# A change to a kernel

A Trainium2 kernel in Tile for eight cores. Each change is traced through the code before it is run; then its result is given, and at the end why.

## The inputs

From the reference program:

~~~python
D_MODEL = 1024
BATCH = 1
SEQ = 1024
DEPTH = 1
MIX_WIDTH = D_MODEL
ATTN_WIDTH = MIX_WIDTH // 2
POOL_WIDTH = MIX_WIDTH - ATTN_WIDTH
HEAD_DIM = 64
N_HEADS = ATTN_WIDTH // HEAD_DIM
POOL_WINDOWS = (2, 4, 8, 16)
N_POOL_GROUPS = len(POOL_WINDOWS)
POOL_GROUP = POOL_WIDTH // N_POOL_GROUPS
D_FF = 4 * D_MODEL
PLE_DIM = 256
Q_BLOCK = 128
LN_EPS = 1e-5
RMS_EPS = 1e-6
DN_ALPHA = float((2 * DEPTH) ** 0.25)
DN_BETA = float((8 * DEPTH) ** -0.25)
PROJ_WIDTH = 3 * ATTN_WIDTH + POOL_WIDTH
kernel_name = "hymba_stickbreak_pool_deepnorm"
_first_inputs = setup_float32
_narrow_inputs = setup_float32
~~~

The reference program's inputs, by name, type and shape, before any split over the cores:

~~~text
x: bfloat16 [1, 1024, 1024]
p: bfloat16 [1, 1, 1024, 256]
emb_ln_g: bfloat16 [1024]
emb_ln_b: bfloat16 [1024]
w_in: bfloat16 [1, 1024, 2048]
attn_out_g: bfloat16 [1, 512]
w_pool: bfloat16 [1, 4, 128, 128]
pool_scale: bfloat16 [1, 512]
w_out: bfloat16 [1, 1024, 1024]
ln1_g: bfloat16 [1, 1024]
ln1_b: bfloat16 [1, 1024]
w_up: bfloat16 [1, 1024, 4096]
w_down: bfloat16 [1, 4096, 1024]
ln2_g: bfloat16 [1, 1024]
ln2_b: bfloat16 [1, 1024]
w_ple: bfloat16 [1, 256, 1024]
w_ple_gate: bfloat16 [1, 1024, 1024]
ln3_g: bfloat16 [1, 1024]
ln3_b: bfloat16 [1, 1024]
~~~

## The kernel

This version passes the check below.

~~~python
import concourse.bass as bass
from concourse import mybir
from concourse.libnrt import PhysicalAddress, logical_to_physical_core_id
from concourse.replica_groups import get_dma_mask_from_physical
BF = mybir.dt.bfloat16
F32 = mybir.dt.float32
AF = mybir.ActivationFunctionType
OP = mybir.AluOpType
ALPHA = float(2 ** 0.25)
LN_EPS = 1e-5
RMS_EPS = 1e-6
CORES = [list(range(8))]
ROW = ("core_a", "core_b", "hbm")
def input_shard_spec():
    return {"p": (None, None, ROW, None)}
def kernel(tc, ins, outs):
    nc = tc.nc
    out = outs[0]
    pid = nc.partition_id()
    x = ins["x"][0]
    w_in = ins["w_in"][0]
    w_out = ins["w_out"][0]
    w_up = ins["w_up"][0]
    w_down = ins["w_down"][0]
    w_gate = ins["w_ple_gate"][0]
    w_ple = ins["w_ple"][0]
    cp = tc.alloc_tile_pool(name="const", bufs=1)
    wp = tc.alloc_tile_pool(name="weights", bufs=1)
    sp = tc.alloc_tile_pool(name="work", bufs=1)
    ap = tc.alloc_tile_pool(name="attn", bufs=1)
    nsm, ntp = [4], [2]
    pp = tc.alloc_tile_pool(name="psum", bufs=1, space=bass.MemoryType.PSUM)
    def big():
        return pp.tile([128, 1024], F32, name="big", tag="big", bufs=1)
    def tps():
        return pp.tile([128, 8, 128], BF, name="tps", tag="tps", bufs=ntp[0])
    def small():
        return pp.tile([128, 512], F32, name="sm", tag="sm", bufs=nsm[0])
    def halves():
        return [pp.tile([128, 512], F32, name="half", tag="half", bufs=4) for _ in range(2)]
    PARTS = ((0, 512), (512, 768), (768, 1024))
    def row_parts():
        return [pp.tile([128, 512], F32, name="half", tag="half", bufs=4)[:, 0:b - a] for a, b in PARTS]
    ET = mybir.EngineType
    ms = tc.manual_schedule(engines={ET.PE, ET.Activation, ET.DVE, ET.Pool, ET.SP})
    ms.__enter__()
    warm = cp.tile([128, 512], BF, name="warm")
    nc.vector.memset(warm[:], 0.0)
    dum = cp.tile([128, 1], F32, name="dum")
    nc.scalar.activation(dum[:], warm[:, 0:1], AF.Sigmoid)
    BC = ["emb_ln_g", "emb_ln_b", "ln1_g", "ln1_b", "ln2_g", "ln2_b", "ln3_g", "ln3_b"]
    vrow = cp.tile([128, 3, 1024], BF, name="vrow")
    for i in range(3):
        nc.vector.memset(vrow[:, i].bitcast(F32), 0.0)
    cnt = ap.tile([128, 128], F32, name="cnt", bufs=1)
    nc.gpsimd.iota(cnt[:], pattern=[[1, 128]], base=1, channel_multiplier=0, allow_small_or_imprecise_dtypes=True)
    band = ap.tile([128, 3, 128], BF, name="band")
    ident = cp.tile([128, 128], BF, name="ident")
    nc.gpsimd.memset(ident[:], 0.0)
    nc.gpsimd.affine_select(out=ident[:], in_=ident[:], pattern=[[-1, 128]], compare_op=OP.not_equal,
                            fill=1.0, base=0, channel_multiplier=1)
    inv = ap.tile([128, 128], F32, name="inv", bufs=1)
    nc.vector.reciprocal(out=inv[:], in_=cnt[:])
    dist = ap.tile([128, 128], F32, name="dist")
    nc.gpsimd.iota(dist[:], pattern=[[1, 128]], base=0, channel_multiplier=-1, allow_small_or_imprecise_dtypes=True)
    def rowload(eng, i):
        src = ins[BC[i]][:] if i < 2 else ins[BC[i]][0]
        eng.dma_start(out=vrow[i % 4 * 32:i % 4 * 32 + 1, i // 4], in_=src.unsqueeze(0))
    rowload(nc.gpsimd, 0)
    rowload(nc.gpsimd, 1)
    wtab = ap.tile([128, 4, 2], F32, name="wtab")
    for g, w in enumerate((2, 4, 8, 16)):
        nc.gpsimd.memset(wtab[:, g, 0:1], float(w))
        nc.gpsimd.memset(wtab[:, g, 1:2], 1.0 / w)
    win = ap.tile([128, 2], F32, name="win")
    nc.gpsimd.tensor_copy(out=win[:], in_=wtab[:, bass.ds(pid // 2, 1)].rearrange("p o c -> p (o c)"))
    mask = cp.tile([128, 128], BF, name="mask")
    nc.gpsimd.memset(mask[:], 0.0)
    nc.gpsimd.affine_select(out=mask[:], in_=mask[:], pattern=[[-1, 128]], compare_op=OP.is_gt,
                            fill=-1e30, base=0, channel_multiplier=1)
    neghalf = cp.tile([128, 8], F32, name="neghalf")
    nc.gpsimd.memset(neghalf[:], -0.5)
    ones = cp.tile([128, 128], BF, name="ones")
    nc.gpsimd.memset(ones[:], 1.0)
    negones = cp.tile([128, 128], BF, name="negones")
    nc.gpsimd.memset(negones[:], -1.0)
    epsc = cp.tile([128, 2], F32, name="epsc")
    nc.gpsimd.memset(epsc[:, 0:1], LN_EPS / ALPHA ** 2)
    nc.gpsimd.memset(epsc[:, 1:2], RMS_EPS)
    def rsqrt(dst, var, e):
        nc.scalar.activation(dst, var, AF.Sqrt, bias=epsc[:, e:e + 1])
        nc.vector.reciprocal(out=dst, in_=dst)
    def rsqrt_pool(dst, var, eps):
        nc.gpsimd.tensor_scalar(out=dst, in0=var, scalar1=eps, scalar2=None, op0=OP.add)
        return nc.gpsimd.tensor_tensor(out=dst, in0=dst, in1=neghalf[:, 0:dst.shape[1]], op=OP.pow)
    def rstd_of(mv, eps=LN_EPS / ALPHA ** 2):
        rstd = sp.tile([128, 1], F32, name="rstd", bufs=2)
        nc.vector.tensor_scalar(out=rstd[:], in0=mv[:, 1:2], scalar1=eps, scalar2=None, op0=OP.add)
        i = nc.gpsimd.tensor_tensor(out=rstd[:], in0=rstd[:], in1=neghalf[:, 0:1], op=OP.pow)
        return rstd, i
    xin = [ap.tile([128, 1024], BF, name="xin", bufs=8) for _ in range(8)]
    xr = x.rearrange("(t p) d -> p t d", p=128)
    wq = ap.tile([128, 8, 4, 64], BF, name="wq", tag="b", bufs=3)
    w_in_r = w_in.rearrange("(k p) (s h c) -> p k s h c", p=128, s=4, h=8)
    def wqload(eng, sec):
        eng.dma_start(out=wq[:, :, sec, :],
                      in_=w_in_r[:, :, sec, bass.ds(pid, 1), :].rearrange("p k h c -> p k (h c)"))
    nc.sync.dma_start(out=xin[0][:], in_=xr[:, 0])
    xown = sp.tile([128, 1024], BF, name="xown")
    nc.sync.dma_start(out=xown[:], in_=x[bass.ds(pid * 128, 128), :])
    wqload(nc.scalar, 0)
    wqload(nc.sync, 1)
    wqload(nc.scalar, 2)
    wqload(nc.sync, 3)
    nc.gpsimd.dma_start(out=vrow[0:1, 2, 0:512], in_=ins["attn_out_g"][0].unsqueeze(0))
    nc.gpsimd.dma_start(out=vrow[0:1, 2, 512:1024], in_=ins["pool_scale"][0].unsqueeze(0))
    for i in range(2, 4):
        rowload(nc.gpsimd, i)
    for t in range(1, 4):
        nc.sync.dma_start(out=xin[t][:], in_=xr[:, t])
    rowload(nc.sync, 6)
    def stats(src):
        st = sp.tile([128, 2, 6], F32, name="st", bufs=2)
        for h in range(2):
            nc.vector.bn_stats(out=st[:, h], in_=src[:, h * 512:(h + 1) * 512])
        mv = sp.tile([128, 2], F32, name="mv", bufs=2)
        nc.vector.bn_aggr(out=mv[:], in_=st[:])
        rstd, i = rstd_of(mv, LN_EPS)
        return mv, rstd, i
    def dep(a, b, why):
        tc.add_manual_dep(a.ins, b.ins.name,
                          mybir.DependencyInfo(mybir.DependencyClass.Sync, mybir.DependencyReason.DATA), reason=why)
    rstds = ap.tile([128, 8, 1], F32, name="rstds")
    with tc.collective(replica_groups=CORES, shared_outs=[rstds[:]], sems=1) as cc:
        (r,) = cc.sems
        mv0, rstd0, stat_i = stats(xown)
        n = cc.remote_dma_broadcast_einops(rstds[:], rstd0[:], remote_sem=r, repeat="R p f -> S p R f")
        cc.wait_inc(r, n, acquire=[rstds[:]])
    kT0 = ap.tile([128, 1024], BF, name="kT0")
    stat_i = nc.gpsimd.memset(kT0[64:128, :].bitcast(F32), 0.0)
    for i in range(4, 6):
        rowload(nc.gpsimd, i)
    for t in range(4, 8):
        i = nc.sync.dma_start(out=xin[t][:], in_=xr[:, t])
        if t == 5:
            dep(i, stat_i, "the statistics travel first")
    wpl = cp.tile([64, 8, 128], BF, name="wpl")
    nc.sync.dma_start(out=wpl[:], in_=ins["w_pool"][0].rearrange("g (h c) d -> c (g h) d", h=2))
    pown = sp.tile([128, 256], BF, name="pown")
    nc.sync.dma_start(out=pown[:], in_=ins["p"][0, 0])
    rowload(nc.sync, 7)
    wo = wp.tile([128, 8, 1024], BF, name="wo", tag="wo")
    wu = wp.tile([128, 8, 4096], BF, name="wu", tag="wu")
    wl = wp.tile([128, 2, 1024], BF, name="wl")
    chain = []
    def wload(dst, src):
        i = nc.sync.dma_start(out=dst, in_=src)
        if len(chain) >= 3:
            dep(i, chain[-3], "limit weight loads in flight")
        chain.append(i)
        return i
    bc = {}
    def bcast(i):
        bc[BC[i]] = cp.tile([128, 1024], BF, name="bc_" + BC[i])
        p = i % 4 * 32
        nc.gpsimd.partition_broadcast(bc[BC[i]][:], vrow[p:p + 1, i // 4])
    w_out_r = w_out.rearrange("(k p) n -> p k n", p=128)
    for k in (4, 6, 0, 2):
        wload(wo[:, k:k + 2], w_out_r[:, k:k + 2])
    wload(wl[:], w_ple.rearrange("(k p) n -> p k n", p=128))
    w_up_r = w_up.rearrange("(k p) n -> p k n", p=128)
    def upload(j):
        return wload(wu[:, :, j * 256:(j + 1) * 256], w_up_r[:, :, j * 256:(j + 1) * 256])
    for j in range(2):
        upload(j)
    for j in range(2, 9):
        upload(j)
    qkT = ap.tile([128, 1024], BF, name="qkT")
    bw = ap.tile([128, 3, 128], F32, name="bw")
    def bands_a():
        W, IW = win[:, 0:1], win[:, 1:2]
        nc.vector.tensor_scalar(out=bw[:, 0], in0=dist[:], scalar1=W, scalar2=IW, op0=OP.is_lt, op1=OP.mult)
        nc.vector.tensor_scalar(out=bw[:, 1], in0=dist[:], scalar1=128.0, scalar2=W, op0=OP.add, op1=OP.is_lt)
        nc.vector.tensor_scalar(out=inv[:], in0=inv[:], scalar1=IW, scalar2=None, op0=OP.max)
        nc.vector.scalar_tensor_tensor(out=bw[:, 2], in0=dist[:], scalar=W, in1=inv[:], op0=OP.is_lt, op1=OP.mult)
    def bands_b():
        nc.vector.tensor_scalar(out=band[:, 1], in0=bw[:, 1], scalar1=win[:, 1:2], scalar2=None, op0=OP.mult)
        for m in (0, 2):
            nc.vector.scalar_tensor_tensor(out=bw[:, m], in0=dist[:], scalar=0.0, in1=bw[:, m], op0=OP.is_ge,
                                           op1=OP.mult)
        for m in (0, 2):
            nc.vector.tensor_tensor(out=band[:, m], in0=bw[:, m], in1=ident[:], op=OP.subtract)
    qkvu = ap.tile([128, 8, 256], BF, name="qkvu")
    send_d = ap.tile([64, 8, 128], BF, name="send_d")
    send_o = ap.tile([128, 8, 64], BF, name="send_o")
    oraw = ap.tile([128, 8, 64], F32, name="oraw")
    ss = ap.tile([128, 8], F32, name="ss")
    rr = ap.tile([128, 8], F32, name="rr")
    foldb = ap.tile([128, 256], F32, name="foldb")
    wqc = ap.tile([128, 8, 256], BF, name="wqc")
    xTs, ws, wTs = {}, {}, {}
    col = {}
    def vectors(blocks, np, copy=nc.vector.tensor_copy):
        for m in blocks:
            vps = tps()
            for k in range(8):
                nc.tensor.transpose(vps[:, k, 0:np], vrow[0:np, m, k * 128:(k + 1) * 128], ident[0:np, 0:np])
            n = np // 32
            vf = cp.tile([128, n, 8], F32, name="vT%d%d" % (m, n))
            copy(out=vf[:].rearrange("p n k -> p k n"),
                                  in_=vps[:, :, 0:np].rearrange("p k (n w) -> p k n w", w=32)[:, :, :, 0])
            for i in range(n):
                if m < 2:
                    col[BC[4 * m + i]] = vf[:, i]
                elif i == 0:
                    col["attn_out_g"], col["pool_scale"] = vf[:, i, 0:4], vf[:, i, 4:8]
    def warmup(n):
        wps = big()
        for i in range(n):
            nc.tensor.matmul(wps[:, 0:512], lhsT=warm[:, 0:128], rhs=warm[:], start=True, stop=True)
    def keep_warm(n):
        wps = small()
        for i in range(n):
            nc.tensor.matmul(wps[:], lhsT=warm[:, 0:128], rhs=warm[:], start=True, stop=True)
    def fold_in():
        gb = ap.tile([128, 2, 8, 128], BF, name="gb", tag="E", bufs=3)
        nc.scalar.copy(out=gb[:, 0], in_=col["emb_ln_g"].unsqueeze(2).to_broadcast([128, 8, 128]))
        nc.vector.tensor_copy(out=gb[:, 1], in_=col["emb_ln_b"].unsqueeze(2).to_broadcast([128, 8, 128]))
        fold = small()
        wqf = wq[:].rearrange("p k s c -> p k (s c)")
        for k in range(8):
            nc.tensor.matmul(fold[:, 0:256], lhsT=gb[:, 0, k], rhs=wqf[:, k], start=(k == 0), stop=(k == 7))
        foldm = ap.tile([128, 256], BF, name="foldm")
        nc.scalar.activation(foldm[:], fold[:, 0:256], AF.Copy, scale=1.0 / 1024)
        load_x(1)
        fold2 = small()
        for k in range(8):
            nc.tensor.matmul(fold2[:, 0:256], lhsT=gb[:, 1, k], rhs=wqf[:, k], start=(k == 0), stop=(k == 7))
        for k in range(8):
            nc.vector.tensor_scalar(out=wqc[:, k], in0=wqf[:, k], scalar1=col["emb_ln_g"][:, k:k + 1], scalar2=None,
                                    op0=OP.mult)
        for k in (0, 4):
            nc.vector.tensor_tensor(out=wqc[:, k:k + 4], in0=wqc[:, k:k + 4],
                                    in1=foldm[:].unsqueeze(1).to_broadcast([128, 4, 256]), op=OP.subtract)
        nc.scalar.copy(out=foldb[:], in_=fold2[:, 0:256])
        bands_a()
    def load_x(t):
        tp = tps()
        for k in range(8):
            nc.tensor.transpose(tp[:, k], xin[t][:, k * 128:(k + 1) * 128], ident[:])
        xTs[t] = ap.tile([128, 8, 128], BF, name="xTa", bufs=3)
        nc.scalar.copy(out=xTs[t][:], in_=tp[:])
    pqs = {}
    def project(t):
        pqs[t] = small()
        for k in range(8):
            nc.tensor.matmul(pqs[t][:, 0:256], lhsT=xTs[t][:, k], rhs=wqc[:, k], start=(k == 0), stop=(k == 7))
    def project_out(t):
        nc.vector.scalar_tensor_tensor(out=qkvu[:, t], in0=pqs[t][:, 0:256], scalar=rstds[:, t], in1=foldb[:],
                                       op0=OP.mult, op1=OP.add)
    def qk(t):
        tq = tps()
        nc.tensor.transpose(tq[:, 0], qkvu[:, t, 0:128], ident[:])
        nc.tensor.transpose(tq[:, 1], qkvu[:, t, 64:192], ident[:])
        cs = slice(t * 128, (t + 1) * 128)
        nc.vector.tensor_copy(out=qkT[:, cs], in_=tq[:, 0])
        nc.vector.tensor_copy(out=kT0[0:64, cs], in_=tq[0:64, 1])
    def pooldiff(t0):
        pd = small()
        for t in range(t0, t0 + 4):
            dst = pd[0:64, (t - t0) * 128:(t - t0 + 1) * 128]
            nc.tensor.matmul(dst, lhsT=qkvu[:, t, 192:256], rhs=band[:, 2 if t == 0 else 0], start=True,
                             stop=(t == 0))
            if t > 0:
                nc.tensor.matmul(dst, lhsT=qkvu[:, t - 1, 192:256], rhs=band[:, 1], start=False, stop=True)
        nc.scalar.copy(out=send_d[:, t0:t0 + 4].rearrange("p a b -> p (a b)"), in_=pd[0:64, :])
    def cuts(t, np):
        N = 128 * (t + 1)
        if np == 3:
            return N, [(640, 1024), (256, 640), (0, 256)]
        np = np or (1 if N <= 512 else 2)
        c = [N * i // np // 128 * 128 for i in range(np)] + [N]
        return N, [(c[i], c[i + 1]) for i in reversed(range(np))]
    bs = {}
    def scores(t, np=None):
        N, parts = cuts(t, np)
        z = big()
        for c0 in reversed(range(0, N, 512)):
            c1 = min(N, c0 + 512)
            nc.tensor.matmul(z[:, c0:c1], lhsT=qkT[:, t * 128:(t + 1) * 128], rhs=kT0[:, c0:c1], start=True,
                             stop=(c1 != N))
            if c1 == N:
                nc.tensor.matmul(z[:, N - 128:N], lhsT=ident[:], rhs=mask[:], start=False, stop=True)
        b = ap.tile([128, 1024], F32, name="b", bufs=3)
        for lo, hi in parts:
            nc.scalar.activation(b[:, lo:hi], z[:, lo:hi], AF.Sigmoid, scale=-0.125)
        bs[t] = b
    def weigh(t, np=None):
        N, parts = cuts(t, np)
        b = bs[t]
        E = ap.tile([128, 1025], F32, name="E", tag="E", bufs=3)
        w = ap.tile([128, 1024], BF, name="w", tag="w", bufs=4)
        nc.gpsimd.memset(E[:, N:N + 1], 1.0)
        for lo, hi in parts:
            rb = b[:, lo:hi][:, ::-1]
            nc.vector.tensor_tensor_scan(E[:, lo:hi][:, ::-1], rb, rb, 1.0 if hi == N else E[:, hi:hi + 1],
                                         OP.mult, OP.bypass)
            eng = nc.vector if np == 3 and lo == 0 else nc.gpsimd
            eng.tensor_tensor(out=w[:, lo:hi], in0=E[:, lo + 1:hi + 1], in1=E[:, lo:hi], op=OP.subtract)
        ws[t] = w
    def wtrans(t):
        wTs[t] = ap.tile([128, 8, 128], BF, name="wT", bufs=3)
        wpiece(0, t + 1, nc.scalar.copy, t)
    def wpiece(a, b, evac, t=7):
        if t not in wTs:
            wTs[t] = ap.tile([128, 8, 128], BF, name="wT", bufs=3)
        tw = tps()
        for kb in reversed(range(a, b)):
            nc.tensor.transpose(tw[:, kb], ws[t][:, kb * 128:(kb + 1) * 128], ident[:])
        evac(out=wTs[t][:, a:b], in_=tw[:, a:b])
    pos = {}
    def attend(t):
        po = pos[t] = small()
        for kb in reversed(range(t + 1)):
            nc.tensor.matmul(po[:, 0:64], lhsT=wTs[t][:, kb], rhs=qkvu[:, kb, 128:192], start=(kb == t),
                             stop=(kb == 0))
        if t < 6:
            attended(t)
    def attended(t):
        sq = ap.tile([128, 64], BF, name="sq", bufs=2)
        nc.scalar.activation(sq[:], pos[t][:, 0:64], AF.Square, scale=0.125, accum_out=ss[:, t:t + 1])
        if t < 7:
            nc.scalar.copy(out=oraw[:, t], in_=pos[t][:, 0:64])
    ple = sp.tile([128, 1024], BF, name="ple")
    pT = sp.tile([128, 2, 128], BF, name="pT")
    yT = sp.tile([128, 4, 128], BF, name="yT")
    scaled = sp.tile([128, 2, 4], F32, name="scaled")
    rcv_d = sp.tile([64, 8, 128], BF, name="rcv_d")
    rcv_o = sp.tile([128, 8, 64], BF, name="rcv_o")
    nx = sp.tile([128, 1024], BF, name="nx")
    res = sp.tile([128, 1024], BF, name="res")
    def affine(dst, nrm, g, b):
        nc.gpsimd.tensor_tensor(out=dst, in0=nrm, in1=bc[g][:], op=OP.mult)
        nc.gpsimd.tensor_tensor(out=dst, in0=dst, in1=bc[b][:], op=OP.add)
    warmup(9)
    load_x(0)
    vectors([0], 64)
    warmup(6)
    fold_in()
    for i in range(9):
        if i >= 7:
            keep_warm(2)
        if i < 8:
            project(i)
        if 0 <= i - 1 < 8:
            qk(i - 1)
        if i < 8:
            project_out(i)
        if i + 2 < 8:
            load_x(i + 2)
        if i >= 4:
            wtrans(i - 4)
        if i >= 5:
            attend(i - 5)
        if i >= 1:
            scores(i - 1, 3 if i == 8 else None)
        if i == 7:
            cx = tc.collective(replica_groups=CORES, shared_outs=[rcv_d[:], rcv_o[:]], sems=2)
            cc = cx.__enter__()
            rd, ro = cc.sems
            rsqrt_pool(rr[:, 0:2], ss[:, 0:2], RMS_EPS)
        if i >= 2:
            weigh(i - 2)
        if i in (7, 8):
            pooldiff((i - 7) * 4)
        if i == 0:
            bands_b()
        if i == 2:
            nc.vector.tensor_scalar(out=nx[:], in0=xown[:], scalar1=mv0[:, 0:1], scalar2=rstd0[:], op0=OP.subtract,
                                    op1=OP.mult)
        if i == 3:
            vectors([2], 32)
            for h, v in enumerate(("attn_out_g", "pool_scale")):
                nc.vector.tensor_scalar(out=scaled[:, h], in0=col[v], scalar1=1.0 / ALPHA, scalar2=None, op0=OP.mult)
        if i == 6:
            tpp = tps()
            for k in range(2):
                nc.tensor.transpose(tpp[:, k], pown[:, k * 128:(k + 1) * 128], ident[:])
            nc.scalar.copy(out=pT[:], in_=tpp[:, 0:2])
    wtrans(5)
    attend(4)
    weigh(7, 3)
    nd = cc.remote_dma_broadcast_einops(rcv_d[:], send_d[:], remote_sem=rd, rearrange="R p S f -> S p R f")
    gbc = big()
    for h in range(2):
        nc.tensor.matmul(gbc[:, h * 512:(h + 1) * 512], lhsT=ones[0:1, :], rhs=vrow[0:1, 0, h * 512:(h + 1) * 512],
                         start=True, stop=True)
    attend(5)
    wtrans(6)
    keep_warm(2)
    wpiece(5, 8, nc.scalar.copy)
    attend(6)
    rsqrt_pool(rr[:, 2:6], ss[:, 2:6], RMS_EPS)
    wpiece(2, 5, nc.scalar.copy)
    wpiece(0, 2, nc.vector.tensor_copy)
    attended(6)
    attend(7)
    attended(7)
    last_rr = rsqrt_pool(rr[:, 6:8], ss[:, 6:8], RMS_EPS)
    nc.vector.tensor_tensor(out=res[:], in0=nx[:], in1=gbc[:], op=OP.mult)
    nc.vector.tensor_tensor(out=send_o[:, 0:6], in0=oraw[:, 0:6],
                            in1=rr[:, 0:6].unsqueeze(2).to_broadcast([128, 6, 64]), op=OP.mult)
    nc.vector.tensor_scalar(out=send_o[:, 6], in0=oraw[:, 6], scalar1=rr[:, 6:7], scalar2=None, op0=OP.mult)
    nc.vector.tensor_scalar(out=send_o[:, 7], in0=pos[7][:, 0:64], scalar1=rr[:, 7:8], scalar2=None, op0=OP.mult)
    no = cc.remote_dma_broadcast_einops(rcv_o[:], send_o[:], remote_sem=ro, rearrange="R p S f -> S p R f")
    cc.wait_inc(rd, nd, acquire=[rcv_d[:]])
    cc.wait_inc(ro, no, acquire=[rcv_o[:]])
    cx.__exit__(None, None, None)
    pl = [small(), small()]
    for h in range(2):
        for k in range(2):
            nc.tensor.matmul(pl[h][:], lhsT=pT[:, k], rhs=wl[:, k, h * 512:(h + 1) * 512], start=(k == 0),
                             stop=(k == 1))
    py = small()
    for g in range(4):
        for h in range(2):
            nc.tensor.matmul(py[:, g * 128:(g + 1) * 128], lhsT=wpl[:, 2 * g + h], rhs=rcv_d[:, 2 * g + h],
                             start=(h == 0), stop=(h == 1))
    nc.scalar.activation(ple[:, 0:512], pl[0][:], AF.Copy, scale=1.0 / ALPHA)
    for g in range(4):
        nc.scalar.activation(yT[:, g], py[:, g * 128:(g + 1) * 128], AF.Copy, scale=scaled[:, 1, g:g + 1])
    nc.scalar.activation(ple[:, 512:1024], pl[1][:], AF.Copy, scale=1.0 / ALPHA)
    nc.scalar.activation(dum[:], epsc[:, 0:1], AF.Sqrt)
    dep(upload(9), last_rr, "the heads travel first")
    for j in range(10, 16):
        upload(j)
    ap.release()
    pp.release()
    nsm[0], ntp[0] = 1, 3
    pp = tc.alloc_tile_pool(name="psum2", bufs=1, space=bass.MemoryType.PSUM, reuse_waits="tile")
    dp = tc.alloc_tile_pool(name="wdown", bufs=1, reuse_waits="tile")
    wd = dp.tile([128, 32, 1024], BF, name="wd")
    wg = wp.tile([128, 8, 1024], BF, name="wg", tag="wo")
    w_down_r = w_down.rearrange("(k p) n -> p k n", p=128)
    for j in range(16):
        wload(wd[:, 2 * j:2 * j + 2], w_down_r[:, 2 * j:2 * j + 2])
    w_gate_r = w_gate.rearrange("(k p) n -> p k n", p=128)
    for k in range(0, 8, 2):
        wload(wg[:, k:k + 2], w_gate_r[:, k:k + 2])
    def ln(ps, g, b, meanwhile, table=None):
        st = sp.tile([128, 4, 6], F32, name="st4", bufs=2)
        raw = [dp.tile([128, 512], BF, name="nrm", tag="nrm", bufs=2) for _ in range(2)]
        dst = [raw[0][:], raw[1][:, 0:256], raw[1][:, 256:512]]
        for c in range(4):
            src = ps[0][:, c * 256:(c + 1) * 256] if c < 2 else ps[c - 1]
            nc.vector.bn_stats(out=st[:, c], in_=src)
        for c in range(2):
            nc.scalar.copy(dst[c], ps[c])
        mv = sp.tile([128, 2], F32, name="mv", bufs=2)
        nc.vector.bn_aggr(out=mv[:], in_=st[:])
        std = sp.tile([128, 1], F32, name="std", bufs=2)
        nc.scalar.activation(std[:], mv[:, 1:2], AF.Sqrt, bias=epsc[:, 0:1])
        meanwhile()
        nc.scalar.copy(dst[2], ps[2])
        minus = dp.tile([128, 128], BF, name="minus")
        nc.vector.tensor_scalar(out=minus[:], in0=negones[:], scalar1=mv[:, 0:1], scalar2=None, op0=OP.mult)
        rstd = sp.tile([128, 1], F32, name="rstd", bufs=2)
        nc.vector.reciprocal(out=rstd[:], in_=std[:])
        diag = dp.tile([128, 128], BF, name="diag")
        nc.vector.tensor_scalar(out=diag[:], in0=ident[:], scalar1=rstd[:], scalar2=None, op0=OP.mult)
        nmr = sp.tile([128, 1], F32, name="nmr", bufs=2)
        nc.vector.scalar_tensor_tensor(out=nmr[:], in0=mv[:, 0:1], scalar=-1.0, in1=rstd[:], op0=OP.mult,
                                       op1=OP.mult)
        if table is not None:
            nc.scalar.activation(dum[:], epsc[:, 0:1], table)
        xT = [dp.tile([128, 5, 128], BF, name="xTd"), dp.tile([128, 3, 128], BF, name="xTs")]
        tn = [pp.tile([128, 4, 128], F32, name="tps", tag="tps", bufs=ntp[0]) for _ in range(3)]
        at = [(0, 0), (0, 1), (1, 0), (1, 1), (1, 2), (2, 0), (2, 1), (2, 2)]
        for c, (i, n) in enumerate(at):
            nc.tensor.matmul(tn[i][:, n], lhsT=raw[c // 4][:, c % 4 * 128:(c % 4 + 1) * 128], rhs=diag[:],
                             start=True, stop=False)
            nc.tensor.matmul(tn[i][:, n], lhsT=minus[:], rhs=diag[:], start=False, stop=True)
        for c, (i, n) in enumerate(at):
            if c < 5:
                nc.vector.tensor_scalar(out=xT[0][:, c], in0=tn[i][:, n], scalar1=col[g][:, c:c + 1],
                                        scalar2=col[b][:, c:c + 1], op0=OP.mult, op1=OP.add)
            else:
                nc.scalar.activation(xT[1][:, c - 5], tn[i][:, n], AF.Identity, bias=col[b][:, c:c + 1],
                                     scale=col[g][:, c:c + 1])
        return (raw, rstd, nmr), [xT[c // 5][:, c % 5] for c in range(8)]
    def normed(rows, h, eng):
        raw, rstd, nmr = rows
        if eng is nc.scalar:
            nc.scalar.activation(raw[h][:], raw[h][:], AF.Identity, bias=nmr[:], scale=rstd[:])
        else:
            eng.tensor_scalar(out=raw[h][:], in0=raw[h][:], scalar1=rstd[:], scalar2=nmr[:], op0=OP.mult, op1=OP.add)
    KORDER = (0, 1, 2, 5, 3, 6, 4, 7)
    def new_res(nrm, g, b, engines):
        for h, eng in enumerate(engines):
            for v, op in ((g, OP.mult), (b, OP.add)):
                for q in (0, 256):
                    cs = slice(h * 512 + q, h * 512 + q + 256)
                    src = nrm[0][h][:, q:q + 256] if op == OP.mult else res[:, cs]
                    eng.tensor_tensor(out=res[:, cs], in0=src, in1=bc[v][:, cs], op=op)
    pm = row_parts()
    for ps, (a, b) in zip(pm, PARTS):
        nc.tensor.matmul(ps, lhsT=ones[32:33, :], rhs=vrow[32:33, 0, a:b], start=True, stop=False)
    for g in range(4):
        for ps, (a, b) in zip(pm, PARTS):
            nc.tensor.matmul(ps, lhsT=yT[:, g], rhs=wo[:, 4 + g, a:b], start=False, stop=False)
    to = tps()
    rof = rcv_o[:].rearrange("p r f -> p (r f)")
    for k in range(4):
        nc.tensor.transpose(to[:, k], rof[:, k * 128:(k + 1) * 128], ident[:])
    for ps, (a, b) in zip(pm, PARTS):
        nc.tensor.matmul(ps, lhsT=ident[:], rhs=res[:, a:b], start=False, stop=False)
    oT = sp.tile([128, 4, 128], BF, name="oT")
    for k in (0, 2):
        nc.vector.tensor_tensor(out=oT[:, k:k + 2], in0=to[:, k:k + 2],
                                in1=scaled[:, 0, k:k + 2].unsqueeze(2).to_broadcast([128, 2, 128]), op=OP.mult)
    for h, k in [(h, k) for k in range(2) for h in range(3)] + [(h, k) for h in range(3) for k in (2, 3)]:
        a, b = PARTS[h]
        nc.tensor.matmul(pm[h], lhsT=oT[:, k], rhs=wo[:, k, a:b], start=False, stop=(k == 3))
    def first_vectors():
        vectors([0, 1], 128, nc.scalar.copy)
        keep_warm(3)
    n1, x1T = ln(pm, "ln1_g", "ln1_b", first_vectors)
    for h in range(2):
        normed(n1, h, nc.scalar)
    hT = dp.tile([128, 32, 128], BF, name="hT")
    for j in range(4):
        ph = halves()
        order = [(f, k) for k in KORDER for f in range(8)] if j == 0 else [(f, k) for f in range(8) for k in range(8)]
        for f, k in order:
            ff = j * 8 + f
            nc.tensor.matmul(ph[f // 4][:, f % 4 * 128:(f % 4 + 1) * 128], lhsT=wu[:, k, ff * 128:(ff + 1) * 128],
                             rhs=x1T[k], start=(k == 0 and (j > 0 or f % 4 == 0)),
                             stop=(k == 7 and (j > 0 or f % 4 == 3)))
        for h in range(2):
            rl = dp.tile([128, 512], BF, name="rl", bufs=2)
            nc.scalar.activation(rl[:], ph[h][:], AF.Relu, scale=ALPHA ** -0.5)
            dst = hT[:, j * 8 + h * 4:j * 8 + h * 4 + 4].rearrange("p a b -> p (a b)")
            nc.vector.tensor_tensor(out=dst, in0=rl[:], in1=rl[:], op=OP.mult)
        if j == 0:
            for i in range(2, 8):
                bcast(i)
        if j == 3:
            new_res(n1, "ln1_g", "ln1_b", (nc.vector, nc.vector))
    every = wp.tile([128, 2, 8, 512], BF, name="every", tag="wu")
    nc.gpsimd.memset(every[:].rearrange("p h r f -> p (h r f)").bitcast(F32), 0.0)
    cx = tc.collective(replica_groups=CORES, shared_outs=[every[:]], sems=4)
    cc = cx.__enter__()
    pdn = row_parts()
    for h, k in [(h, k) for k in range(28) for h in range(3)] + [(h, k) for h in range(3) for k in range(28, 32)]:
        a, b = PARTS[h]
        nc.tensor.matmul(pdn[h], lhsT=hT[:, k], rhs=wd[:, k, a:b], start=(k == 0), stop=(k == 31))
        if k == 27:
            nc.tensor.matmul(pdn[h], lhsT=ident[:], rhs=res[:, a:b], start=False, stop=False)
    n2, x2T = ln(pdn, "ln2_g", "ln2_b", lambda: keep_warm(4), AF.Sigmoid)
    normed(n2, 0, nc.gpsimd)
    normed(n2, 1, nc.gpsimd)
    new_res(n2, "ln2_g", "ln2_b", (nc.vector, nc.gpsimd))
    r3 = dp.tile([128, 1024], BF, name="r")
    st = sp.tile([128, 5, 6], F32, name="st5")
    sg = dp.tile([128, 1024], BF, name="sg")
    PIECES = ((0, 256), (256, 512), (512, 768), (768, 896), (896, 1024))
    def gated(i):
        cs = slice(*PIECES[i])
        nc.vector.tensor_tensor(out=sg[:, cs], in0=sg[:, cs], in1=ple[:, cs], op=OP.mult)
    def added(i):
        cs = slice(*PIECES[i])
        nc.vector.tensor_tensor(out=r3[:, cs], in0=res[:, cs], in1=sg[:, cs], op=OP.add)
    def counted(i):
        nc.vector.bn_stats(out=st[:, i], in_=r3[:, slice(*PIECES[i])])
    def epsilon(i):
        nc.vector.tensor_scalar(out=st[:, i, 2:3], in0=st[:, i, 2:3], scalar1=1024 * LN_EPS / ALPHA ** 2,
                                scalar2=None, op0=OP.add)
    pgs = [pp.tile([128, 512], F32, name="half", tag="half", bufs=4) for _ in range(2)]
    order = [(i, k) for k in KORDER[:4] for i in range(2)] + [(i, k) for i in range(2) for k in KORDER[4:]]
    for i, k in order:
        lo, hi = PIECES[i]
        nc.tensor.matmul(pgs[i][:, 0:256], lhsT=x2T[k], rhs=wg[:, k, lo:hi], start=(k == 0), stop=(k == 7))
    for i, (lo, hi) in enumerate(PIECES):
        if i >= 2:
            pgs.append(pp.tile([128, 512], F32, name="half", tag="half", bufs=4))
            for k in range(8):
                nc.tensor.matmul(pgs[i][:, 0:hi - lo], lhsT=x2T[k], rhs=wg[:, k, lo:hi], start=(k == 0), stop=(k == 7))
        nc.scalar.activation(sg[:, lo:hi], pgs[i][:, 0:hi - lo], AF.Sigmoid)
    for step, i in ((gated, 0), (added, 0), (gated, 1), (counted, 0), (added, 1), (counted, 1), (gated, 2),
                    (gated, 3), (added, 2), (added, 3), (counted, 2), (gated, 4), (counted, 3), (added, 4),
                    (epsilon, 0), (counted, 4)):
        step(i)
    mv = sp.tile([128, 2], F32, name="mv", bufs=2)
    nc.vector.bn_aggr(out=mv[:], in_=st[:])
    rstd = sp.tile([128, 1], F32, name="rstd", bufs=2)
    nc.gpsimd.tensor_tensor(out=rstd[:], in0=mv[:, 1:2], in1=neghalf[:, 0:1], op=OP.pow)
    n3 = [dp.tile([128, 512], F32, name="n3f"), dp.tile([128, 512], BF, name="n3", tag="nrm", bufs=2)]
    y = [dp.tile([128, 512], BF, name="y", bufs=2) for _ in range(2)]
    nmr = sp.tile([128, 1], F32, name="nmr", bufs=2)
    nc.gpsimd.tensor_scalar(out=nmr[:], in0=mv[:, 0:1], scalar1=-1.0, scalar2=rstd[:], op0=OP.mult, op1=OP.mult)
    for c in (0, 256):
        cs = slice(c, c + 256)
        nc.vector.scalar_tensor_tensor(out=n3[0][:, cs], in0=r3[:, cs], scalar=mv[:, 0:1], in1=bc["ln3_g"][:, cs],
                                       op0=OP.subtract, op1=OP.mult)
        nc.vector.scalar_tensor_tensor(out=y[0][:, cs], in0=n3[0][:, cs], scalar=rstd[:], in1=bc["ln3_b"][:, cs],
                                       op0=OP.mult, op1=OP.add)
    for c in (0, 256):
        nc.scalar.activation(n3[1][:, c:c + 256], r3[:, 512 + c:768 + c], AF.Identity, bias=nmr[:], scale=rstd[:])
    for v, op in (("ln3_g", OP.mult), ("ln3_b", OP.add)):
        for c in (0, 256):
            src = n3[1] if op == OP.mult else y[1]
            nc.vector.tensor_tensor(out=y[1][:, c:c + 256], in0=src[:, c:c + 256], in1=bc[v][:, 512 + c:768 + c], op=op)
    ms.__exit__(None, None, None)
    SENT = ((0, 0, 256), (0, 256, 512), (1, 0, 256), (1, 256, 512))
    out_r = out[0].rearrange("(r p) (h f) -> p h r f", p=128, h=2)
    for arm in tc.SwitchCoreId([ET.Pool, ET.SP], n=128):
        rank = arm.logical % 8
        root = PhysicalAddress.from_phys(logical_to_physical_core_id(arm.logical - rank, 0))
        masks = [get_dma_mask_from_physical(logical_to_physical_core_id(arm.logical - rank + i, 0), root.phys)
                 for i in range(8)]
        if rank:
            for i, (h, a, b) in enumerate(SENT):
                cc.remote_dma(every[:, h, rank, a:b], y[h][:, a:b], remote_sem=cc.sems[i], pid=root.pnc,
                              routing_id=root.rid, dma_engine_mask=masks[rank])
        else:
            for h in range(2):
                nc.sync.dma_start(out=out_r[:, h, 0], in_=y[h][:])
            cc.wait_entry_barrier(synchronizes=[every[:]])
            for i, (h, a, b) in enumerate(SENT):
                cc.wait_inc(cc.sems[i], sum(bin(m).count("1") for m in masks[1:]), acquire=[every[:, h, :, a:b]])
            for h, a, b in SENT:
                nc.sync.dma_start(out=out_r[:, h, 1:8, a:b], in_=every[:, h, 1:8, a:b])
    cx.__exit__(None, None, None)
    for pool in (pp, dp, sp, wp, cp):
        pool.release()
~~~

## The check

Each version is built for the chip and then run in the instruction-level simulator with its race detector on. The run must end, and the outputs must be finite and agree with the reference within bounds. A version can fail by a data race, a semaphore race, a deadlock, NaN or inf, wrong values, a read of memory that it has not written, or a refusal by the build. The simulator fills memory that was never written with NaN and refuses most reads of bytes that still belong to an earlier tile. Tile gives a tile its slot at its first write; tiles of one tag take their slots in the order in which the code first writes them, while other ready work may be reordered; a deadlock over slots is found when the kernel is built.

## Change 1, to the kernel above

~~~diff
--- before.py
+++ after.py
@@ -173,7 +173,7 @@
         return wload(wu[:, :, j * 256:(j + 1) * 256], w_up_r[:, :, j * 256:(j + 1) * 256])
     for j in range(2):
         upload(j)
-    for j in range(2, 9):
+    for j in range(2, 8):
         upload(j)
     qkT = ap.tile([128, 1024], BF, name="qkT")
     bw = ap.tile([128, 3, 128], F32, name="bw")
@@ -193,6 +193,8 @@
     qkvu = ap.tile([128, 8, 256], BF, name="qkvu")
     send_d = ap.tile([64, 8, 128], BF, name="send_d")
     send_o = ap.tile([128, 8, 64], BF, name="send_o")
+    nc.gpsimd.memset(send_o[:, 6:8], 0.0)
+    send_l = ap.tile([128, 2, 64], BF, name="send_l")
     oraw = ap.tile([128, 8, 64], F32, name="oraw")
     ss = ap.tile([128, 8], F32, name="ss")
     rr = ap.tile([128, 8], F32, name="rr")
@@ -305,9 +307,10 @@
             rb = b[:, lo:hi][:, ::-1]
             nc.vector.tensor_tensor_scan(E[:, lo:hi][:, ::-1], rb, rb, 1.0 if hi == N else E[:, hi:hi + 1],
                                          OP.mult, OP.bypass)
-            eng = nc.vector if np == 3 and lo == 0 else nc.gpsimd
-            eng.tensor_tensor(out=w[:, lo:hi], in0=E[:, lo + 1:hi + 1], in1=E[:, lo:hi], op=OP.subtract)
+            eng = nc.vector if np == 3 and lo <= 256 else nc.gpsimd
+            last = eng.tensor_tensor(out=w[:, lo:hi], in0=E[:, lo + 1:hi + 1], in1=E[:, lo:hi], op=OP.subtract)
         ws[t] = w
+        return last
     def wtrans(t):
         wTs[t] = ap.tile([128, 8, 128], BF, name="wT", bufs=3)
         wpiece(0, t + 1, nc.scalar.copy, t)
@@ -333,10 +336,11 @@
             nc.scalar.copy(out=oraw[:, t], in_=pos[t][:, 0:64])
     ple = sp.tile([128, 1024], BF, name="ple")
     pT = sp.tile([128, 2, 128], BF, name="pT")
-    yT = sp.tile([128, 4, 128], BF, name="yT")
+    yT = [sp.tile([128, 2, 128], BF, name="yT", bufs=2) for _ in range(2)]
     scaled = sp.tile([128, 2, 4], F32, name="scaled")
     rcv_d = sp.tile([64, 8, 128], BF, name="rcv_d")
     rcv_o = sp.tile([128, 8, 64], BF, name="rcv_o")
+    rcv_l = sp.tile([128, 8, 64], BF, name="rcv_l")
     nx = sp.tile([128, 1024], BF, name="nx")
     res = sp.tile([128, 1024], BF, name="res")
     def affine(dst, nrm, g, b):
@@ -365,12 +369,12 @@
         if i >= 1:
             scores(i - 1, 3 if i == 8 else None)
         if i == 7:
-            cx = tc.collective(replica_groups=CORES, shared_outs=[rcv_d[:], rcv_o[:]], sems=2)
+            cx = tc.collective(replica_groups=CORES, shared_outs=[rcv_d[:], rcv_o[:], rcv_l[:]], sems=3)
             cc = cx.__enter__()
-            rd, ro = cc.sems
+            rd, ro, rl_sem = cc.sems
             rsqrt_pool(rr[:, 0:2], ss[:, 0:2], RMS_EPS)
         if i >= 2:
-            weigh(i - 2)
+            weighed = weigh(i - 2)
         if i in (7, 8):
             pooldiff((i - 7) * 4)
         if i == 0:
@@ -389,8 +393,10 @@
             nc.scalar.copy(out=pT[:], in_=tpp[:, 0:2])
     wtrans(5)
     attend(4)
+    nd = cc.remote_dma_broadcast_einops(rcv_d[:], send_d[:], remote_sem=rd, rearrange="R p S f -> S p R f")
+    cc.wait_inc(rd, nd, acquire=[rcv_d[:]])
+    dep(upload(8), weighed, "the pooled differences travel first")
     weigh(7, 3)
-    nd = cc.remote_dma_broadcast_einops(rcv_d[:], send_d[:], remote_sem=rd, rearrange="R p S f -> S p R f")
     gbc = big()
     for h in range(2):
         nc.tensor.matmul(gbc[:, h * 512:(h + 1) * 512], lhsT=ones[0:1, :], rhs=vrow[0:1, 0, h * 512:(h + 1) * 512],
@@ -400,38 +406,54 @@
     keep_warm(2)
     wpiece(5, 8, nc.scalar.copy)
     attend(6)
+    wpiece(2, 5, nc.scalar.copy)
     rsqrt_pool(rr[:, 2:6], ss[:, 2:6], RMS_EPS)
-    wpiece(2, 5, nc.scalar.copy)
+    nc.vector.tensor_tensor(out=send_o[:, 0:6], in0=oraw[:, 0:6],
+                            in1=rr[:, 0:6].unsqueeze(2).to_broadcast([128, 6, 64]), op=OP.mult)
+    no = cc.remote_dma_broadcast_einops(rcv_o[:], send_o[:], remote_sem=ro, rearrange="R p S f -> S p R f")
+    cc.wait_inc(ro, no, acquire=[rcv_o[:]])
     wpiece(0, 2, nc.vector.tensor_copy)
     attended(6)
     attend(7)
     attended(7)
-    last_rr = rsqrt_pool(rr[:, 6:8], ss[:, 6:8], RMS_EPS)
+    rsqrt_pool(rr[:, 6:8], ss[:, 6:8], RMS_EPS)
+    py = [small(), small()]
+    for g in range(4):
+        for h in range(2):
+            nc.tensor.matmul(py[g // 2][:, g % 2 * 128:(g % 2 + 1) * 128], lhsT=wpl[:, 2 * g + h],
+                             rhs=rcv_d[:, 2 * g + h], start=(h == 0), stop=(h == 1))
+    for g in range(2):
+        nc.scalar.activation(yT[0][:, g], py[0][:, g * 128:(g + 1) * 128], AF.Copy, scale=scaled[:, 1, g:g + 1])
+    for g in range(2):
+        nc.vector.tensor_scalar(out=yT[1][:, g], in0=py[1][:, g * 128:(g + 1) * 128],
+                                scalar1=scaled[:, 1, 2 + g:3 + g], scalar2=None, op0=OP.mult)
+    nc.vector.tensor_scalar(out=send_l[:, 0], in0=oraw[:, 6], scalar1=rr[:, 6:7], scalar2=None, op0=OP.mult)
+    last = nc.vector.tensor_scalar(out=send_l[:, 1], in0=pos[7][:, 0:64], scalar1=rr[:, 7:8], scalar2=None,
+                                   op0=OP.mult)
     nc.vector.tensor_tensor(out=res[:], in0=nx[:], in1=gbc[:], op=OP.mult)
-    nc.vector.tensor_tensor(out=send_o[:, 0:6], in0=oraw[:, 0:6],
-                            in1=rr[:, 0:6].unsqueeze(2).to_broadcast([128, 6, 64]), op=OP.mult)
-    nc.vector.tensor_scalar(out=send_o[:, 6], in0=oraw[:, 6], scalar1=rr[:, 6:7], scalar2=None, op0=OP.mult)
-    nc.vector.tensor_scalar(out=send_o[:, 7], in0=pos[7][:, 0:64], scalar1=rr[:, 7:8], scalar2=None, op0=OP.mult)
-    no = cc.remote_dma_broadcast_einops(rcv_o[:], send_o[:], remote_sem=ro, rearrange="R p S f -> S p R f")
-    cc.wait_inc(rd, nd, acquire=[rcv_d[:]])
-    cc.wait_inc(ro, no, acquire=[rcv_o[:]])
+    for arm in tc.SwitchCoreId([ET.Pool], n=128):
+        rank = arm.logical % 8
+        me = logical_to_physical_core_id(arm.logical, 0)
+        for t in (6, 7):
+            if t == rank:
+                nc.gpsimd.tensor_copy(out=rcv_l[:, t], in_=send_l[:, t - 6])
+                continue
+            there = PhysicalAddress.from_phys(logical_to_physical_core_id(arm.logical - rank + t, 0))
+            cc.remote_dma(rcv_l[:, rank], send_l[:, t - 6], remote_sem=rl_sem, pid=there.pnc,
+                          routing_id=there.rid, dma_engine_mask=get_dma_mask_from_physical(me, there.phys))
+        if rank >= 6:
+            cc.wait_inc(rl_sem, 80, acquire=[rcv_l[:]])
+            nc.gpsimd.tensor_copy(out=rcv_o[:], in_=rcv_l[:])
     cx.__exit__(None, None, None)
     pl = [small(), small()]
     for h in range(2):
         for k in range(2):
             nc.tensor.matmul(pl[h][:], lhsT=pT[:, k], rhs=wl[:, k, h * 512:(h + 1) * 512], start=(k == 0),
                              stop=(k == 1))
-    py = small()
-    for g in range(4):
-        for h in range(2):
-            nc.tensor.matmul(py[:, g * 128:(g + 1) * 128], lhsT=wpl[:, 2 * g + h], rhs=rcv_d[:, 2 * g + h],
-                             start=(h == 0), stop=(h == 1))
-    nc.scalar.activation(ple[:, 0:512], pl[0][:], AF.Copy, scale=1.0 / ALPHA)
-    for g in range(4):
-        nc.scalar.activation(yT[:, g], py[:, g * 128:(g + 1) * 128], AF.Copy, scale=scaled[:, 1, g:g + 1])
-    nc.scalar.activation(ple[:, 512:1024], pl[1][:], AF.Copy, scale=1.0 / ALPHA)
+    for h in range(2):
+        nc.scalar.activation(ple[:, h * 512:(h + 1) * 512], pl[h][:], AF.Copy, scale=1.0 / ALPHA)
     nc.scalar.activation(dum[:], epsc[:, 0:1], AF.Sqrt)
-    dep(upload(9), last_rr, "the heads travel first")
+    dep(upload(9), last, "the heads travel first")
     for j in range(10, 16):
         upload(j)
     ap.release()
@@ -507,7 +529,7 @@
         nc.tensor.matmul(ps, lhsT=ones[32:33, :], rhs=vrow[32:33, 0, a:b], start=True, stop=False)
     for g in range(4):
         for ps, (a, b) in zip(pm, PARTS):
-            nc.tensor.matmul(ps, lhsT=yT[:, g], rhs=wo[:, 4 + g, a:b], start=False, stop=False)
+            nc.tensor.matmul(ps, lhsT=yT[g // 2][:, g % 2], rhs=wo[:, 4 + g, a:b], start=False, stop=False)
     to = tps()
     rof = rcv_o[:].rearrange("p r f -> p (r f)")
     for k in range(4):
@@ -548,7 +570,7 @@
             new_res(n1, "ln1_g", "ln1_b", (nc.vector, nc.vector))
     every = wp.tile([128, 2, 8, 512], BF, name="every", tag="wu")
     nc.gpsimd.memset(every[:].rearrange("p h r f -> p (h r f)").bitcast(F32), 0.0)
-    cx = tc.collective(replica_groups=CORES, shared_outs=[every[:]], sems=4)
+    cx = tc.collective(replica_groups=CORES, shared_outs=[every[:]], sems=5)
     cc = cx.__enter__()
     pdn = row_parts()
     for h, k in [(h, k) for k in range(28) for h in range(3)] + [(h, k) for h in range(3) for k in range(28, 32)]:
@@ -620,16 +642,20 @@
                  for i in range(8)]
         if rank:
             for i, (h, a, b) in enumerate(SENT):
-                cc.remote_dma(every[:, h, rank, a:b], y[h][:, a:b], remote_sem=cc.sems[i], pid=root.pnc,
+                cc.remote_dma(every[:, h, rank, a:b], y[h][:, a:b], remote_sem=cc.sems[i if rank < 6 else 4], pid=root.pnc,
                               routing_id=root.rid, dma_engine_mask=masks[rank])
         else:
             for h in range(2):
                 nc.sync.dma_start(out=out_r[:, h, 0], in_=y[h][:])
             cc.wait_entry_barrier(synchronizes=[every[:]])
+            engines = [bin(m).count("1") for m in masks]
             for i, (h, a, b) in enumerate(SENT):
-                cc.wait_inc(cc.sems[i], sum(bin(m).count("1") for m in masks[1:]), acquire=[every[:, h, :, a:b]])
+                cc.wait_inc(cc.sems[i], sum(engines[1:6]), acquire=[every[:, h, 1:6, a:b]])
+            cc.wait_inc(cc.sems[4], 4 * sum(engines[6:]), acquire=[every[:, :, 6:8]])
             for h, a, b in SENT:
-                nc.sync.dma_start(out=out_r[:, h, 1:8, a:b], in_=every[:, h, 1:8, a:b])
+                nc.sync.dma_start(out=out_r[:, h, 1:6, a:b], in_=every[:, h, 1:6, a:b])
+            for r in (6, 7):
+                nc.sync.dma_start(out=out_r[:, :, r], in_=every[:, :, r])
     cx.__exit__(None, None, None)
     for pool in (pp, dp, sp, wp, cp):
         pool.release()
~~~

### Trace

1. The diff in order.
 - upload(8) leaves the early loop, which now runs j = 2..7.
 - `send_l` [128,2,64] BF is added to `attn`, and a memset zeroes `send_o[:, 6:8]`.
 - `weigh` gives the piece with lo = 256 to Vector when np = 3, and returns its last subtract.
 - `yT` becomes two tiles; `rcv_l` [128,8,64] BF joins `work`.
 - The middle collective gets a third semaphore, `rl_sem`.
 - The send of `send_d` and the wait on `rd` move before `weigh(7, 3)`; upload(8) follows.
 - `send_o` is sent and awaited before `attend(7)`; `py` becomes two `sm` tiles and moves up.
 - A `SwitchCoreId([ET.Pool])` sends `send_l` with `remote_dma`.
 - The last collective has five semaphores; ranks 6 and 7 use the fifth.

2. upload(8). `weighed` is overwritten each trip from i = 2; at i = 8 it holds the result of `weigh(6)`. There N = 896 and np = 2, so the cuts are 0, 384, 896, and the last piece is (0, 384) on Pool. The SP load waits for that Pool subtract, which precedes the new wait on `rd`. `chain[-3]` is upload(5). Columns 2048..2303 of `wu` are still written once, before the up-projection reads them. Nothing on Pool waits for this load, so no cycle closes here.

3. `weigh(7, 3)`. The pieces are (640,1024), (256,640) and (0,256). Pool writes `E[:, 1024:1025]` and subtracts the first piece, reading E 640..1024. Vector scans (256,640) from `E[:, 640:641]`, then reads E 256..640. The last reads 0..256. Each column has a writer, and both operands start at partition 0, so the quadrant hazard does not arise.

4. Can Pool hang at `cc.wait_inc(rd, nd, acquire=[rcv_d[:]])` before `weigh(7, 3)`? The wait needs `send_d` from every core. Its two halves come from `pooldiff(0)` at i = 7 and `pooldiff(4)` at i = 8, both earlier. Those need `qkvu` and `band`, and ACT is earlier held, among others, by `scores(7)` taking a `b` slot, freed by the scan in `weigh(4)`. `wtrans(5)` and `attend(4)` need `weigh(5)`, also earlier. No core's send depends on work behind its own wait.

5. The second exchange. `rr[:, 0:2]` was made at i = 7 and `rr[:, 2:6]` is made just before the multiply. `ss[:, 5]` comes from `attended(5)` inside `attend(5)`, and `attend(6)` does not call `attended`. Thus `send_o[:, 0:6]` is complete, and 6:8 holds zeros from the memset, so the broadcast reads no NaN. Wait `ro` is fed by all cores' sends, none of which needs `oraw[:, 6]` or `pos[7]`. Ranks 6 and 7 receive zeros, to be replaced in the switch.

6. PSUM slots of `sm`. The late order is attend(5), keep_warm, attend(6), attend(7), py0, py1, pl0, pl1, with 4 slots. At the latest py0 waits for pos[5], read by `attended(5)`; py1 for the warm tile; pl0 for pos[6], whose readers are in `attended(6)`; pl1 for pos[7], whose last read is the write of `send_l[:, 1]`. That read waits on `rr[:, 7:8]`, made on Pool from `attended(7)`. Vector meets the two py1 reads earlier, and PE has produced py1 before pl1. No cycle. Each g group in py ends before the next `start=True` clears the bank's bits, as the Trainium skill's page on PSUM requires.

7. `yT`. Group g uses `yT[g // 2][:, g % 2]`. g = 0,1 are written on ACT from py0; g = 2,3 on Vector from py1 with `scaled[:, 1, 2]` and `[:, 1, 3]`. The scalars are fp32 [P,1], with one PSUM input, and the output is in SBUF; legal. The name `yT` with bufs=2 gives both tiles live slots.

8. The switch. On rank 0, t = 6 sends `send_l[:, 0]` into slot 0 of core 6's `rcv_l`, and t = 7 sends `send_l[:, 1]` to core 7. On rank 6, t = 6 copies locally into slot 6 and t = 7 sends. On rank 7, t = 6 sends, and t = 7 copies slot 7 from `send_l[:, 1]`. Cores 6 and 7 thus have 8 slots filled: seven remote, one local, all disjoint. The GpSimd copies stay in SBUF and each core handles its own partitions. `rcv_o[:]` is then replaced after its broadcast was acquired, and PE's transposes of `rof` come later.

9. Does 80 equal the arrivals? Seven senders each raise the semaphore by the bits of their mask. 80 is not a multiple of 7, so equal masks cannot give it; 7 × 16 would be 112, and 80 would then be met early. The passing code sums `bin(m).count("1")` per mask instead of a constant times 7, which points to unequal masks. With three peers on 16 engines and four on 8, 48 + 32 = 80. Cores 6 and 7 each have three peers among 4..7 and four in 0..3, and a trn2 chip is two dies of four cores, so the split fits both receivers. The mask function is not printed, so this is supported but not proved.

10. Can a peer write `rcv_l` before core 6 has entered the collective? Every Pool has already sent two broadcasts and waited on `rd` and `ro`, each fed by all eight cores of that same collective. A completed wait therefore shows that the peers are inside it. No earlier write to `rcv_l` exists.

11. Last collective. Ranks 1..5 raise sems 0..3, awaited with `sum(engines[1:6])`. Ranks 6 and 7 raise sems[4] four times each, awaited as `4 * sum(engines[6:])`, the full total, so no partial set can meet it. `out_r[:, :, r]` and `every[:, :, r]` are both [128,2,512]. Rows 0, 1:6, 6, 7 cover the output.

12. Space. Growth is 256 bytes in `attn` and 1024 in `work`. The second phase is the larger: const 27072, weights 86016, work 15072, wdown 88576, in all 216736 before and 217760 after. The first phase ends near 214176. The passing total is already past 208 KiB (212992), so this build's limit lies higher and is not printed; 1 KiB more probably fits. This remains a small risk.

13. Weighing. Slots, queue order, index maps and the split semaphores close. The riskiest access is the read of `rcv_l` on ranks 6 and 7, closed by `cc.wait_inc(rl_sem, 80, acquire=[rcv_l[:]])` if the masks are 16 and 8. A wrong count would surface as a race or a hang. The switch inside the manual schedule and the space limit are lesser doubts. The forecast is a pass.

Verdict before the run: it passes the check (chance of passing: 66 in 100).

### Result

The version was refused by the build.

~~~text
ValueError: Not enough space for pool "wdown" with 86.5 kb per partition, max_allocated=0 in MemoryType.SB. There was 85.6875 kb per partition left
Pool allocated at kernel.py:541
~~~

## Trying a fix

Pool `wdown` needs 86.5 KiB per partition, and 85.6875 KiB is left: 832 bytes short. `attn` is released by then, so `const`, `weights` and `work` take the rest. Step 12 counted the growth but guessed that it fits. In `work` the two `yT` tiles hold 512 bytes each, as much as the old one. The line `rcv_l = sp.tile([128, 8, 64], BF, name="rcv_l")` adds 8 x 64 x 2 = 1024 bytes. Without it 86.6875 KiB would be left, 192 bytes over the need. A repair can keep those 1024 bytes out of the second phase. The last read of `rcv_l` is the copy into `rcv_o` in the switch, before `ap.release()`, so `attn` can hold it; shrinking `wd` or another live tile would cost data still needed.

~~~diff
--- before.py
+++ after.py
@@ -341,5 +341,5 @@
     rcv_d = sp.tile([64, 8, 128], BF, name="rcv_d")
     rcv_o = sp.tile([128, 8, 64], BF, name="rcv_o")
-    rcv_l = sp.tile([128, 8, 64], BF, name="rcv_l")
+    rcv_l = ap.tile([128, 8, 64], BF, name="rcv_l")
     nx = sp.tile([128, 1024], BF, name="nx")
     res = sp.tile([128, 1024], BF, name="res")
~~~

The second phase returns to the passing version's total, 192 bytes under the limit. The first phase's total does not change, as `work` gives what `attn` takes. The bytes may now be reused by `wdown`, but on ranks 6 and 7 the copy that waits for the count comes first, and no peer writes to the other ranks' `rcv_l`. What remains is what the refusal hid: the unproved count of 80 and the switch in the manual schedule. Chance of passing: 71 in 100.

The patched version passed the check.

The pass confirms that the shortage came from `work` and that `rcv_l` can live in `attn`; it also clears the count of 80 and the switch for the check, though the patched version was not run on a chip. The patch cures the refusal and keeps the whole change. "shrinking `wd` or another live tile would cost data still needed" is too strong: `r3` could share `sg`, whose columns nothing reads after `added(i)`.

## Why change 1 failed

The build's rule is that a pool must fit in what the pools still allocated leave per partition. `attn` is released before `wdown` is allocated, while `work` stays to the end. What protected these lines before the change was a small margin alone. In the patched version `rcv_l` goes with `attn`, and a `wdown` tile that takes its bytes waits for its last use.

On a chip. The build refuses this version, so no program exists and nothing reaches a chip.

The trace in hindsight. Step 12 went wrong: "The passing total is already past 208 KiB (212992), so this build's limit lies higher". Its const figure of 27072 is 4096 too high. Only `for i in range(2, 8): bcast(i)` makes broadcast tiles, six of 2048 bytes and not eight, so const is 22976, counting small tiles in 32-byte units. The passing total is then 212640, under 212992, and the new one 213664, which is 672 bytes over. The first-phase figure of 214176 carries the same excess and should be 210080; moving `rcv_l` to `attn` leaves it there. Step 13 then ranked the space limit among the lesser doubts, although it was the fault. The Trainium skill's SBUF page gives about 208 KiB usable. The message implies 160 bytes less still; what takes them is not shown.

Step 2's "Nothing on Pool waits for this load" is too wide: the memset of `every`, which takes the slot of `wu`, comes after it. That memset is far behind the subtract that the load waits for, so no cycle closes.

Steps 4 and 10 treat `cc.wait_inc` as a wait that Pool executes. By default it executes nothing; later accesses to the acquired buffers wait. Step 10's conclusion can be drawn instead from the Vector order: the `yT[1]` operations read `py[1]`, made from `rcv_d`, before `send_l` is written. The patched version keeps that order.

The count of 80 in step 9 stands unchanged in the patched version, which passed.

To carry over. When a change adds a tile to a pool that stays live beside a nearly full one, add up every live pool in bytes, counting only tiles the loops actually create. If the passing kernel's sum exceeds the stated limit, recount the sum before assuming a higher limit.
